# Second expert's gate/up weight loads issued block by block in the first MoE pair

A Trainium2 kernel in raw Bass, reviewed for correctness before it was run.

## The reference

~~~python
import jax, jax.numpy as jnp
from jax import lax
import numpy as np
D_MODEL = 1024
BATCH = 1
SEQ = 256
DEPTH = 1
DEC_BATCH = 8
DEC_SEQ = 1
PAST_LEN = 2048
PAGE_SIZE = 128
GLA_HEADS = 4
GLA_KEY_WIDTH = D_MODEL // 2
GLA_VAL_WIDTH = D_MODEL
GLA_DK = GLA_KEY_WIDTH // GLA_HEADS
GLA_DV = GLA_VAL_WIDTH // GLA_HEADS
GLA_GATE_RANK = 16
GLA_GATE_TAU = 16.0
GLA_CHUNK = 64
RG_WIDTH = D_MODEL
RG_BLOCKS = 8
RG_BLOCK_W = RG_WIDTH // RG_BLOCKS
CONV_W = 4
RG_C = 8.0
N_BRANCH = 2
N_IN = 2 * GLA_KEY_WIDTH + 2 * GLA_VAL_WIDTH + GLA_GATE_RANK + RG_WIDTH + N_BRANCH * D_MODEL
N_EXPERTS = 32
TOP_K = 4
D_EXPERT = D_MODEL
SWIGLU_LIMIT = 7.0
SWIGLU_ALPHA = 1.702
MOE_BLOCK = 128
DEEPNORM_ALPHA = (2.0 * DEPTH) ** 0.25
DEEPNORM_BETA = (8.0 * DEPTH) ** -0.25
LN_EPS = 1e-5
kernel_name = 'gla_rglru_moe_deepnorm_step'
def _layernorm(x, g, b):
    xf = x.astype(jnp.float32)
    mu = jnp.mean(xf, axis=-1, keepdims=True)
    var = jnp.mean(jnp.square(xf - mu), axis=-1, keepdims=True)
    return ((xf - mu) * lax.rsqrt(var + LN_EPS) * g.astype(jnp.float32) + b.astype(jnp.float32)).astype(x.dtype)
def _gla(q, k, v, log_a, s0):
    n_b, s_len, n_h, _ = q.shape
    dv = v.shape[-1]
    c = min(GLA_CHUNK, s_len)
    n_chunks = -(-s_len // c)
    pad = n_chunks * c - s_len
    def to_chunks(t):
        t = jnp.pad(t, ((0, 0), (0, pad), (0, 0), (0, 0)))
        return t.reshape(n_b, n_chunks, c, n_h, t.shape[-1]).transpose(1, 0, 3, 2, 4)
    mask = jnp.tril(jnp.ones((c, c), dtype=bool))
    def step(state, chunk):
        qc, kc, vc, gc = chunk
        b = jnp.cumsum(gc, axis=2)
        b_last = b[:, :, -1:, :]
        q_e = qc * jnp.exp(b)
        k_e = kc * jnp.exp(-b)
        scores = jnp.where(mask, jnp.einsum('bhtd,bhsd->bhts', q_e, k_e), 0.0)
        o = jnp.einsum('bhts,bhsv->bhtv', scores, vc) + jnp.einsum('bhtd,bhdv->bhtv', q_e, state)
        state = jnp.exp(b_last)[:, :, 0, :, None] * state + jnp.einsum('bhsd,bhsv->bhdv', kc * jnp.exp(b_last - b), vc)
        return state, o
    s_final, o = lax.scan(step, s0, (to_chunks(q), to_chunks(k), to_chunks(v), to_chunks(log_a)))
    o = o.transpose(1, 0, 3, 2, 4).reshape(n_b, n_chunks * c, n_h, dv)[:, :s_len]
    return o, s_final
def _rglru_scan(a, bx, h0):
    def combine(l, r):
        a_l, b_l = l
        a_r, b_r = r
        return a_l * a_r, a_r * b_l + b_r
    a_cum, h = lax.associative_scan(combine, (a, bx), axis=1)
    h = h + a_cum * h0[:, None, :]
    return h, h[:, -1]
def _token_mixers(x, s_gla, h0, conv_buf, w_in, gla_w_a2, gla_b_a, gla_norm_g, rg_conv_w, rg_conv_b,
                  rg_w_a, rg_b_a, rg_w_x, rg_b_x, rg_lambda, b_merge, w_branch, w_o):
    f32 = jnp.float32
    n_b, s_len, _ = x.shape
    proj = jnp.einsum('bsd,dn->bsn', x, w_in)
    cuts = (GLA_KEY_WIDTH, 2 * GLA_KEY_WIDTH, 2 * GLA_KEY_WIDTH + GLA_VAL_WIDTH,
            2 * GLA_KEY_WIDTH + 2 * GLA_VAL_WIDTH, 2 * GLA_KEY_WIDTH + 2 * GLA_VAL_WIDTH + GLA_GATE_RANK,
            2 * GLA_KEY_WIDTH + 2 * GLA_VAL_WIDTH + GLA_GATE_RANK + RG_WIDTH)
    q, k, v, g_out, a_low, xr, merge = jnp.split(proj, cuts, axis=-1)
    q = q.astype(f32).reshape(n_b, s_len, GLA_HEADS, GLA_DK) * (GLA_DK ** -0.5)
    k = k.astype(f32).reshape(n_b, s_len, GLA_HEADS, GLA_DK)
    v = v.astype(f32).reshape(n_b, s_len, GLA_HEADS, GLA_DV)
    log_a = jax.nn.log_sigmoid((a_low @ gla_w_a2 + gla_b_a).astype(f32)) / GLA_GATE_TAU
    o, s_gla_new = _gla(q, k, v, log_a.reshape(n_b, s_len, GLA_HEADS, GLA_DK), s_gla.astype(f32))
    mu = jnp.mean(o, axis=-1, keepdims=True)
    var = jnp.mean(jnp.square(o - mu), axis=-1, keepdims=True)
    o = (o - mu) * lax.rsqrt(var + LN_EPS) * gla_norm_g.astype(f32).reshape(GLA_HEADS, GLA_DV)
    o = o.reshape(n_b, s_len, GLA_VAL_WIDTH) * jax.nn.silu(g_out.astype(f32))
    conv_in = jnp.concatenate([conv_buf.astype(xr.dtype), xr], axis=1)
    xc = rg_conv_b.astype(f32) + sum(conv_in[:, j:j + s_len].astype(f32) * rg_conv_w[j].astype(f32)
                                     for j in range(CONV_W))
    conv_new = conv_in[:, s_len:]
    xb = xc.reshape(n_b, s_len, RG_BLOCKS, RG_BLOCK_W)
    r = jax.nn.sigmoid(jnp.einsum('bsnc,ncd->bsnd', xb, rg_w_a.astype(f32)).reshape(n_b, s_len, RG_WIDTH) + rg_b_a)
    i = jax.nn.sigmoid(jnp.einsum('bsnc,ncd->bsnd', xb, rg_w_x.astype(f32)).reshape(n_b, s_len, RG_WIDTH) + rg_b_x)
    log_a_rg = -RG_C * r * jax.nn.softplus(-rg_lambda.astype(f32))
    a = jnp.exp(log_a_rg)
    bx = jnp.sqrt(-jnp.expm1(2.0 * log_a_rg)) * (i * xc)
    h, h_new = _rglru_scan(a, bx, h0.astype(f32))
    gate_gla, gate_rg = jnp.split(jax.nn.sigmoid((merge + b_merge).astype(f32)), N_BRANCH, axis=-1)
    merged = (gate_gla * jnp.einsum('bsv,vd->bsd', o.astype(x.dtype), w_branch[0])
              + gate_rg * jnp.einsum('bsv,vd->bsd', h.astype(x.dtype), w_branch[1]))
    out = jnp.einsum('bsd,de->bse', merged.astype(x.dtype), w_o)
    return out, s_gla_new, h_new, conv_new
def _moe(x2d, router_w, router_b, moe_w_gu, moe_b_gu, moe_w_down, moe_b_down):
    f32 = jnp.float32
    n_tok, d = x2d.shape
    m = n_tok * TOP_K
    logits = jnp.dot(x2d.astype(f32), router_w.astype(f32)) + router_b.astype(f32)
    top_val, top_idx = lax.top_k(logits, TOP_K)
    top_w = jax.nn.softmax(top_val, axis=-1)
    flat_e = top_idx.reshape(-1).astype(jnp.int32)
    flat_tok = jnp.repeat(jnp.arange(n_tok, dtype=jnp.int32), TOP_K)
    flat_w = top_w.reshape(-1)
    order = jnp.argsort(flat_e)
    e_sorted = flat_e[order]
    counts = jnp.bincount(flat_e, length=N_EXPERTS).astype(jnp.int32)
    padded = (counts + MOE_BLOCK - 1) // MOE_BLOCK * MOE_BLOCK
    start_sorted = jnp.cumsum(counts) - counts
    ends_pad = jnp.cumsum(padded)
    start_pad = ends_pad - padded
    dest = start_pad[e_sorted] + jnp.arange(m, dtype=jnp.int32) - start_sorted[e_sorted]
    n_blocks = -(-m // MOE_BLOCK) + N_EXPERTS
    n_rows = n_blocks * MOE_BLOCK
    row_tok = jnp.full((n_rows,), n_tok, jnp.int32).at[dest].set(flat_tok[order])
    row_w = jnp.zeros((n_rows,), f32).at[dest].set(flat_w[order])
    block_e = jnp.minimum(jnp.searchsorted(ends_pad, jnp.arange(n_blocks, dtype=jnp.int32) * MOE_BLOCK, side='right'),
                          N_EXPERTS - 1)
    x_pad = jnp.concatenate([x2d, jnp.zeros((1, d), x2d.dtype)], axis=0)
    def expert_block(args):
        e, tok = args
        xb = x_pad[tok]
        hgu = xb @ moe_w_gu[e] + moe_b_gu[e]
        gate, up = hgu[:, :D_EXPERT], hgu[:, D_EXPERT:]
        gate = jnp.minimum(gate, SWIGLU_LIMIT)
        up = jnp.clip(up, -SWIGLU_LIMIT, SWIGLU_LIMIT)
        act = (up + 1.0) * gate * jax.nn.sigmoid(SWIGLU_ALPHA * gate)
        return act @ moe_w_down[e] + moe_b_down[e]
    out = lax.map(expert_block, (block_e, row_tok.reshape(n_blocks, MOE_BLOCK)))
    y = jnp.zeros((n_tok + 1, d), f32).at[row_tok].add(row_w[:, None] * out.reshape(n_rows, d).astype(f32))
    return y[:n_tok].astype(x2d.dtype)
def _decoder_layer(x, s_gla, h0, conv_buf, ln1_g, ln1_b, w_in, gla_w_a2, gla_b_a, gla_norm_g, rg_conv_w,
                   rg_conv_b, rg_w_a, rg_b_a, rg_w_x, rg_b_x, rg_lambda, b_merge, w_branch, w_o, ln2_g, ln2_b,
                   router_w, router_b, moe_w_gu, moe_b_gu, moe_w_down, moe_b_down):
    mix, s_gla_new, h_new, conv_new = _token_mixers(
        x, s_gla, h0, conv_buf, w_in, gla_w_a2, gla_b_a, gla_norm_g, rg_conv_w, rg_conv_b,
        rg_w_a, rg_b_a, rg_w_x, rg_b_x, rg_lambda, b_merge, w_branch, w_o)
    x = _layernorm(DEEPNORM_ALPHA * x + mix, ln1_g, ln1_b)
    n_b, s_len, d = x.shape
    ffn = _moe(x.reshape(n_b * s_len, d), router_w, router_b, moe_w_gu, moe_b_gu, moe_w_down, moe_b_down)
    x = _layernorm(DEEPNORM_ALPHA * x + ffn.reshape(n_b, s_len, d), ln2_g, ln2_b)
    return x, s_gla_new, h_new, conv_new
def setup_inputs(seed: int = 0) -> dict:
    key = jax.random.key(seed)
    ks = jax.random.split(key, 32)
    f32 = jnp.float32
    L, D, E, F = DEPTH, D_MODEL, N_EXPERTS, D_EXPERT
    def nrm(k, shape, scale):
        return jax.random.normal(k, shape, f32) * scale
    u = jax.random.uniform(ks[17], (L, RG_WIDTH), f32, 0.9, 0.999)
    s = u ** (1.0 / RG_C)
    rg_lambda = jnp.log(s) - jnp.log1p(-s)
    return {
        'x_prompt': nrm(ks[0], (BATCH, SEQ, D), 1.0),
        'x_sample': nrm(ks[1], (DEC_BATCH, DEC_SEQ, D), 1.0),
        'state_gla': nrm(ks[2], (L, DEC_BATCH, GLA_HEADS, GLA_DK, GLA_DV), 0.1),
        'state_rglru': nrm(ks[3], (L, DEC_BATCH, RG_WIDTH), 0.5),
        'state_conv': nrm(ks[4], (L, DEC_BATCH, CONV_W - 1, RG_WIDTH), 1.0),
        'ln1_g': 1.0 + nrm(ks[5], (L, D), 0.02),
        'ln1_b': nrm(ks[6], (L, D), 0.02),
        'w_in': nrm(ks[7], (L, D, N_IN), D ** -0.5),
        'gla_w_a2': nrm(ks[8], (L, GLA_GATE_RANK, GLA_KEY_WIDTH), GLA_GATE_RANK ** -0.5),
        'gla_b_a': nrm(ks[9], (L, GLA_KEY_WIDTH), 0.1),
        'gla_norm_g': 1.0 + nrm(ks[10], (L, GLA_VAL_WIDTH), 0.02),
        'rg_conv_w': nrm(ks[11], (L, CONV_W, RG_WIDTH), CONV_W ** -0.5),
        'rg_conv_b': nrm(ks[12], (L, RG_WIDTH), 0.02),
        'rg_w_a': nrm(ks[13], (L, RG_BLOCKS, RG_BLOCK_W, RG_BLOCK_W), RG_BLOCK_W ** -0.5),
        'rg_b_a': nrm(ks[14], (L, RG_WIDTH), 0.02),
        'rg_w_x': nrm(ks[15], (L, RG_BLOCKS, RG_BLOCK_W, RG_BLOCK_W), RG_BLOCK_W ** -0.5),
        'rg_b_x': nrm(ks[16], (L, RG_WIDTH), 0.02),
        'rg_lambda': rg_lambda,
        'b_merge': nrm(ks[18], (L, N_BRANCH * D), 0.02),
        'w_branch': nrm(ks[19], (L, N_BRANCH, GLA_VAL_WIDTH, D), GLA_VAL_WIDTH ** -0.5),
        'w_o': nrm(ks[20], (L, D, D), D ** -0.5 * DEEPNORM_BETA),
        'ln2_g': 1.0 + nrm(ks[21], (L, D), 0.02),
        'ln2_b': nrm(ks[22], (L, D), 0.02),
        'router_w': nrm(ks[23], (L, D, E), D ** -0.5),
        'router_b': nrm(ks[24], (L, E), 0.01),
        'moe_w_gu': nrm(ks[25], (L, E, D, 2 * F), D ** -0.5),
        'moe_b_gu': nrm(ks[26], (L, E, 2 * F), 0.02),
        'moe_w_down': nrm(ks[27], (L, E, F, D), F ** -0.5 * DEEPNORM_BETA),
        'moe_b_down': nrm(ks[28], (L, E, D), 0.02),
    }
def reference(x_prompt, x_sample, state_gla, state_rglru, state_conv, ln1_g, ln1_b, w_in, gla_w_a2, gla_b_a,
              gla_norm_g, rg_conv_w, rg_conv_b, rg_w_a, rg_b_a, rg_w_x, rg_b_x, rg_lambda, b_merge, w_branch, w_o,
              ln2_g, ln2_b, router_w, router_b, moe_w_gu, moe_b_gu, moe_w_down, moe_b_down):
    n_prompt = x_prompt.shape[0]
    xp, xs = x_prompt, x_sample
    gla_p, rg_p, conv_p, gla_s, rg_s, conv_s = [], [], [], [], [], []
    for layer in range(DEPTH):
        params = (ln1_g[layer], ln1_b[layer], w_in[layer], gla_w_a2[layer], gla_b_a[layer], gla_norm_g[layer],
                  rg_conv_w[layer], rg_conv_b[layer], rg_w_a[layer], rg_b_a[layer], rg_w_x[layer], rg_b_x[layer],
                  rg_lambda[layer], b_merge[layer], w_branch[layer], w_o[layer], ln2_g[layer], ln2_b[layer],
                  router_w[layer], router_b[layer], moe_w_gu[layer], moe_b_gu[layer], moe_w_down[layer],
                  moe_b_down[layer])
        xp, g_new, h_new, c_new = _decoder_layer(
            xp, jnp.zeros((n_prompt, GLA_HEADS, GLA_DK, GLA_DV), jnp.float32),
            jnp.zeros((n_prompt, RG_WIDTH), jnp.float32),
            jnp.zeros((n_prompt, CONV_W - 1, RG_WIDTH), x_prompt.dtype), *params)
        gla_p.append(g_new)
        rg_p.append(h_new)
        conv_p.append(c_new)
        xs, g_new, h_new, c_new = _decoder_layer(
            xs, state_gla[layer], state_rglru[layer], state_conv[layer], *params)
        gla_s.append(g_new)
        rg_s.append(h_new)
        conv_s.append(c_new)
    return (xp, xs, jnp.stack(gla_p), jnp.stack(rg_p), jnp.stack(conv_p),
            jnp.stack(gla_s), jnp.stack(rg_s), jnp.stack(conv_s))
_drawn_inputs = setup_inputs
def setup_inputs(seed=0):
    import zlib
    import numpy as np
    out = dict(_drawn_inputs(seed))
    spreads = {}
    factors = {'gla_norm_g': 5.151,
     'rg_b_a': 8.0,
     'rg_b_x': 7.833,
     'b_merge': 8.0,
     'ln2_g': 7.534,
     'ln2_b': 7.758,
     'moe_b_gu': 8.0,
     'moe_b_down': 6.101,
     'router_b': 3.344}
    for name, (base, spread) in spreads.items():
        noise = np.random.default_rng([zlib.crc32(name.encode()), seed]).standard_normal(out[name].shape)
        drawn = base * np.exp(spread * noise) if base else spread * noise
        out[name] = __import__('jax').numpy.asarray(drawn.astype(out[name].dtype))
    for name, factor in factors.items():
        out[name] = (out[name] * factor).astype(out[name].dtype)
    return out
~~~

## The kernel before

This version passed the check below.

Parts that the change does not touch are left out, as marked.

~~~python
import itertools
from contextlib import ExitStack
import concourse.bass as bass
from concourse import mybir
F32 = mybir.dt.float32
BF16 = mybir.dt.bfloat16
F32R = mybir.dt.float32r
I32 = mybir.dt.int32
ALU = mybir.AluOpType
ACT = mybir.ActivationFunctionType
AX_X = mybir.AxisListType.X
P = 128
D = 1024
NB = D // P
SEQ, DEC = 256, 8
T = SEQ + DEC
H, DK, DV = 4, 128, 256
CH = 64
NCH = SEQ // CH
RANK = 16
CW = 4
CIN = CW - 1 + SEQ + DEC * CW
COUT = CIN - (CW - 1)
E = 32
SPLITS = 3
CAP = 64
PAIRS = E // 2
PASSES = -(-T // CAP)
MIDDLE = 5
F = D
ALPHA = 2.0 ** 0.25
EPS = 1e-5
LIMIT, SWISH = 7.0, 1.702
TILES = [(0, P), (P, P), (2 * P, DEC)]
NT = len(TILES)
FAR = 4096.0
WCOL = 256
SLOT = NB * T
PACK = {}
# ... lines 40 to 45 left out
NPACK = _at
Y_BLOCKS = (range(4), range(4, 6), range(6, NB))
OUT_CONVP, OUT_CONVS, OUT_HP, OUT_HS = 0, 24, 24 + 192, 24 + 192 + 8
NOUT = OUT_HS + NB * DEC
# ... lines 50 to 64 left out
def build(nc, xT, w_in, w_branch, w_o, gla_w_a2, rg_w_a, rg_w_x, state_gla, pack, b_gu, ln2_g, ln2_b,
          router_b, w_gu, w_down, b_down, y_prompt, y_sample, gla_prompt, gla_sample, small):
    jobs = mixer_jobs()
    job = {n: i for i, n in enumerate(jobs)}
# ... lines 69 to 88 left out
    NSPLIT = len(split_jobs)
    NX = NSPLIT - 3 * NB
    split_of = {n: p for p, n in enumerate(split_jobs)}
    M0 = split_of["m0"]
    with ExitStack() as ctx:
        def sb(name, shape, dt=F32):
            return ctx.enter_context(nc.sbuf_tensor(name, shape, dt))
        def ps(name, shape):
            return ctx.enter_context(nc.psum_tensor(name, shape, F32))
        def sem(name):
            return ctx.enter_context(nc.semaphore(name))
        gu_at = -(-nc.sbuf_base // 32) * 32
        gu_w = sb("gu_w", [P, NB, 2 * F])
        dn_w = sb("dn_w", [P, NB, D])
        ring = dn_w[:, :, :].rearrange("p (s a) n -> p s (a n)", a=2).rearrange("p s (k n) -> p s k n", n=WCOL)
        gate_w = gu_w[:, 7, :].rearrange("p (w n d) -> p w n d", w=2, n=NB)
        dstate = [gu_w[:, 5 + i // 2, (i % 2) * D:(i % 2 + 1) * D] for i in range(4)]
        x_in = sb("x_in", [P, NB, T])
        WB = NB * P
# ... lines 108 to 123 left out
        HALF = H * T
# ... lines 125 to 135 left out
        vT = blocks(slot(9), NB)
        spare = gu_w[:, 5:7, :].rearrange("p a n -> p (a n)")
        za = blocks(slot(1, 224, HALF), H)
        bc = za
# ... lines 140 to 154 left out
        rw_b = slot(9, 1800, NB * E).rearrange("p (k e) -> p k e", k=NB)
        ln2 = gu_w[:, 0, :].rearrange("p (a n) -> p a n", a=2)
        dn_odd = [blocks(slot(5, 0, 4 * D), 4), blocks(slot(3, 0, 2 * D), 2), blocks(slot(0, 0, 2 * D), 2)]
        odd_blocks = [(0, i) for i in range(4)] + [(1, 0), (1, 1), (2, 0), (2, 1)]
        yacc = blocks(slot(4), NB)
        xg = blocks(slot(2, 0, NB * 2 * CAP), NB)
        HF = F // 2
# ... lines 162 to 171 left out
        b3 = slot(1, 1024, F).bitcast(BF16)[0:3 * E, :]
        braw = gu_w[0:3 * E, 4, :]
        y2 = slot(0, 0, NT * D).rearrange("p (t n) -> p t n", t=NT)
        consts = sb("consts", [P, NPACK])
# ... lines 176 to 219 left out
        QD = D // 4
# ... lines 221 to 231 left out
        NRX = (PASSES + 1) * E
# ... lines 233 to 242 left out
        GATE, UP, DOWN, ACTT = (pool4[:, i, :] for i in range(4))
        GATH, SCAT, SCAT2 = ub, ob, ub
        GATE1, UP1 = ob[:, 0, :], ob[:, 1, :]
        MID = [ob[:, 0, :], ob[:, 1, :], ub[:, 0, :], ub[:, 1, :]]
        FIN = [[ub[:, 0, :], ub[:, 1, :]], [ob[:, 0, :], ob[:, 1, :]]]
        FIND, SUMD = DOWN[:, 0:QD], GATE[:, 0:2]
        DOWN_EVEN, DOWN_LAST = GATE, [UP[:, 0:QD], ACTT[:, 0:QD]]
# ... lines 250 to 279 left out
        small_done = sem("small_done")
        gu_in = [sem(f"gu_in{k}") for k in range(NB // 2)]
        dn_even_in = [sem(f"dn_even_in{q}") for q in range(NB // 4)]
        dn_odd_in = [sem(f"dn_odd_in{i}") for i in range(3)]
        dn_one_in, gu_one_in = sem("dn_one_in"), sem("gu_one_in")
        dn_cols_in = [[sem(f"dn_cols_in{s}{i}") for i in range(2)] for s in range(2)]
        cols_done = sem("cols_done")
        gu_used, dn_used = sem("gu_used"), sem("dn_used")
        braw_in, b3_step, oh_ready = sem("braw_in"), sem("b3_step"), sem("oh_ready")
        eo_last = [sem(f"eo_last{i}") for i in range(2)]
# ... lines 290 to 315 left out
            i = tile_of[split_jobs[p]][0]
            eng.wait_ge(tile_in[i % 4], 16 * (i // 4 + 1))
        class Steps:
            def __init__(self, eng, s):
                self.eng, self.s, self.n, self.base = eng, s, 0, 0
            def done(self, ins):
                ins.then_inc(self.s, 1)
                self.n += 1
            def settle(self):
                self.eng.wait_ge(self.s, self.base + self.n)
        def moe_loops(eng, body, amid=None, last=PAIRS - 1):
            with eng.Fori(1, MIDDLE if amid else PAIRS // 2) as pair:
                body(pair, pair)
            if amid:
                amid()
                with eng.Fori(MIDDLE, PAIRS // 2) as pair:
                    body(pair, pair)
            eng.wait_ge(flag_done, 1)
            over = eng.value_load(flag[0:1, 0:1], min_val=0, max_val=1)
            with eng.If(over == 1):
                with eng.Fori(0, PASSES - 1) as turn:
                    with eng.Fori(PAIRS // 2, PAIRS - 1) as pair:
                        body(turn * PAIRS + pair, pair)
                    body(turn * PAIRS + (PAIRS - 1), PAIRS - 1)
                    with eng.Fori(0, PAIRS // 2) as pair:
                        body(turn * PAIRS + PAIRS + pair, pair)
            rest = over * ((PASSES - 1) * PAIRS)
            with eng.Fori(PAIRS // 2, last) as pair:
                body(rest + pair, pair)
            return rest + last
        block = ctx.enter_context(nc.Block())
        @block.sync
        def _(sp):
            def load_gu(k, e):
                rows = w_gu[0, e, k // 2 * 2 * P:(k // 2 + 1) * 2 * P, :].rearrange("(p a) n -> p a n", a=2)
                sp.dma_start(gu_w[:, k, :], rows[:, k % 2, :]).then_inc(gu_in[k // 2], 16)
            def load_two(k, e):
                sp.dma_start(gu_w[:, 2 * k:2 * k + 2, :], w_gu[0, bass.ds(e, 1), 2 * k * P:(2 * k + 2) * P, :]
                             .rearrange("e (p a) n -> (e p) a n", a=2)).then_inc(gu_in[k], 16)
            def down_rows(e, q):
                return w_down[0, bass.ds(e, 1), 4 * q * P:(4 * q + 4) * P, :].rearrange("e (p a) n -> (e p) a n", a=4)
            def load_even(q, e):
                sp.dma_start(dn_w[:, 4 * q:4 * q + 4, :], down_rows(e, q)).then_inc(dn_even_in[q], 16)
            def load_first(i):
                own = slice(i % 2 * 2, i % 2 * 2 + 2)
                sp.dma_start(dn_w[:, 2 * i:2 * i + 2, :], down_rows(0, i // 2)[:, own, :]).then_inc(dn_even_in[i // 2], 16)
            def load_odd(i, e):
                rows = (down_rows(e, 0), down_rows(e, 1)[:, 0:2, :], down_rows(e, 1)[:, 2:4, :])[i]
                sp.dma_start(dn_odd[i], rows).then_inc(dn_odd_in[i], 16)
            def load_one(half):
                own = slice(2 * half, 2 * half + 2)
                sp.dma_start(dn_odd[0][:, own, :], down_rows(1, 0)[:, own, :]
                             ).then_inc((dn_odd_in[0], dn_one_in)[half], 16)
            def load_x(half):
                own = slice(4 * half, 4 * half + 4)
                sp.dma_start(x_raw[:, own, :], xT[:, own, :]).then_inc(x_landed[half], 16)
            load_x(0)
            for i, (name, b, matrix, col) in enumerate(tiles):
                if i >= 4:
                    sp.wait_ge(w_lo, 2 * (i - 4) + 2)
                sp.dma_start(ring[:, i % 4, :, :],
                             matrix[:, col:col + WCOL].rearrange("(k p) n -> p k n", p=P)).then_inc(tile_in[i % 4], 16)
                if i == 0:
                    load_x(1)
                if i == 2:
                    sp.wait_ge(pads_set, 2)
                    sp.dma_start(low_w[:, :, 0:RANK], w_in[0, :, low0:low0 + RANK].rearrange("(k p) n -> p k n", p=P)
                                 ).then_inc(low_in, 16)
                    for j in range(4):
                        sp.dma_start(a2[32 * j:32 * j + RANK, :], gla_w_a2[0]).then_inc(a2_in, 16)
                    sp.dma_start(consts[:, :], pack).then_inc(pack_in, 16)
                if name == "wo" and b == 0:
                    wait_drained(sp, f"ot{NB - 1}")
                    sp.dma_start(x_res, xT).then_inc(x_again, 16)
                    wait_drained(sp, f"b1{NB - 1}")
                    load_one(0)
                if i == len(tiles) - 5:
                    wait_filled(sp, f"i{NB - 1}")
                    load_gu(7, 0)
                    sp.wait_ge(b3_step, 3)
                    load_gu(4, 0)
                    sp.wait_ge(od_full, DEC)
                    for b in range(4):
                        sp.wait_ge(dst_out[b], 32)
                    load_gu(5, 0)
                    load_gu(6, 0)
                if i == 3:
                    for part in range(3):
                        sp.dma_start(braw[part * E:(part + 1) * E, :], b_gu[0]).then_inc(braw_in, 16)
                if i == 3:
                    sp.dma_start(gate_w[:, 0, :, :], rg_w_a[0].rearrange("n c d -> c n d")).then_inc(gate_in, 16)
                    sp.dma_start(gate_w[:, 1, :, :], rg_w_x[0].rearrange("n c d -> c n d")).then_inc(gate_in, 16)
            for i in range(len(tiles) - 4, len(tiles)):
                sp.wait_ge(w_lo, 2 * i + 2)
                load_first(i % 4)
                if i == len(tiles) - 4:
                    wait_drained(sp, f"b0{NB - 1}")
                    load_odd(1, 1)
                    wait_filled(sp, f"b0{NB - 1}")
                    load_gu(3, 0)
            for p in range(SPLITS):
                wait_filled(sp, f"wo{NB - SPLITS + p}")
                load_gu((split_of[f"wo{NB - SPLITS + p}"]) % SPLITS, 0)
            wait_drained(sp, f"wo{NB - 1}")
            load_one(1)
            sp.wait_ge(lgt_full, 1)
            load_odd(2, 1)
            def next_gu(n, e):
                for k in range(NB // 2):
                    sp.wait_ge(gu_used, n * NB + 2 * k + 2 - NB)
                    load_two(k, e)
            def next_dn(n, e, odd):
                for i, used in enumerate((4, 6, 8) if odd else (4, 8)):
                    sp.wait_ge(dn_used, n * NB + used - 2 * NB)
                    (load_odd if odd else load_even)(i, e)
            def body(it, pair):
                for j in range(2):
                    e = j if pair is PAIRS - 1 else pair * 2 + 2 + j
                    next_gu(it * 2 + 2 + j, e)
                    next_dn(it * 2 + 2 + j, e, j)
            for k in range(2):
                rows = w_gu[0, 1, 0:2 * P, :].rearrange("(p a) n -> p a n", a=2)
                sp.wait_ge(gu_used, k + 1)
                sp.dma_start(gu_w[:, k, :], rows[:, k, :]).then_inc((gu_in[0], gu_one_in)[k], 16)
            for k in range(1, NB // 2):
                sp.wait_ge(gu_used, 2 * k + 2)
                load_two(k, 1)
            next_gu(2, 2)
            next_dn(2, 2, 0)
            next_dn(3, 3, 1)
            next_gu(3, 3)
            n = moe_loops(sp, body, last=PAIRS - 2) * 2 + 2
            for j in range(2):
                next_gu(n + j, E - 2 + j)
            next_dn(n, E - 2, 0)
            sp.wait_ge(dn_used, n * NB + 4 - NB)
            load_odd(0, E - 1)
            sp.wait_ge(dn_used, n * NB)
            for s in range(2):
                for i in range(2):
                    cols = slice(s * HF, (s + 1) * HF)
                    sp.dma_start(dn_odd[1 + i][:, :, cols], down_rows(E - 1, 1)[:, 2 * i:2 * i + 2, cols]
                                 ).then_inc(dn_cols_in[s][i], 16)
            sp.wait_ge(gu_used, (n + 1) * NB + 1)
            for i, row in enumerate((ln2_g, ln2_b)):
                sp.dma_start(ln2[:, i, :], row.partition_broadcast(P).rearrange("p a e -> p (a e)")).then_inc(ln2_in, 16)
            sp.wait_ge(y2_done, 1)
            sp.dma_start(y_prompt[0, 0:P, :], y2[:, 0, :]).then_inc(stored, 16)
            for s in range(2):
                cols = slice(s * HF, (s + 1) * HF)
                sp.wait_ge(y2_done, s + 2)
                sp.dma_start(y_prompt[0, P:SEQ, cols], y2[:, 1, cols]).then_inc(stored, 16)
            sp.wait_ge(stored, 16 * 7)
        @block.gpsimd
        def _(pool):
            g = nc.gpsimd
            g.memset(ident[:, :], 0.0).then_inc(pool_c, 1)
            g.memset(keep[:, :], 1.0).then_inc(pool_c, 1)
            g.iota(iota[:, :], pattern=[[1, CAP]], base=0, channel_multiplier=0,
                   allow_small_or_imprecise_dtypes=True).then_inc(pool_c, 1)
            pool.wait_ge(pool_c, 4)
            g.affine_select(out=ident[:, :], in_=ident[:, :], compare_op=ALU.not_equal, fill=1.0, base=0,
                            pattern=[[-1, P]], channel_multiplier=1).then_inc(pool_c, 1)
            g.affine_select(out=before[:, :], in_=ones[:, :], compare_op=ALU.is_gt, fill=0.0, base=0,
                            pattern=[[1, P]], channel_multiplier=-1).then_inc(pool_c, 1)
            for c in range(2):
                pool.wait_ge(pool_c, 6 + c)
                g.affine_select(out=causal[c * CH:(c + 1) * CH, :], in_=ones[c * CH:(c + 1) * CH, 0:CH],
                                compare_op=ALU.is_ge, fill=0.0, base=0, pattern=[[1, CH]],
                                channel_multiplier=-1).then_inc(pool_c, 1)
            pool.wait_ge(pool_c, 8)
            g.memset(keep[:, 0:SEQ:CH], 0.0).then_inc(pool_c, 1)
            g.memset(keep[:, SEQ:T], 0.0).then_inc(pool_c, 1)
            for part in range(3):
                pool.wait_ge(pool_c, 10 + part)
                g.iota(which[part * E:(part + 1) * E, :], pattern=[[0, CAP]], base=0, channel_multiplier=1,
                       allow_small_or_imprecise_dtypes=True).then_inc(pool_c, 1)
            pool.wait_ge(pool_c, 13)
            g.iota(eid[:, 0:E], pattern=[[1, E]], base=0, channel_multiplier=0,
                   allow_small_or_imprecise_dtypes=True).then_inc(pool_c, 1)
            pool.wait_ge(pool_c, 14)
            g.memset(eid[:, E:E + 1], 0.0).then_inc(pool_c, 1)
            pool.dma_start(rb[:, :], router_b.partition_broadcast(P).rearrange("p a e -> p (a e)")).then_inc(rb_in, 16)
            for name in ("kt0", "kt1", "kd", "sc"):
                wait_filled(pool, name)
            pool.wait_ge(gla_in, 5)
            for b in range(4):
                pool.dma_start(dstate[b].rearrange("p (h v) -> p h v", h=H),
                               state_gla[0, b].rearrange("h p v -> p h v")).then_inc(dst_in[b], 16)
            pool.wait_ge(pool_c, 15)
            def state_load(b):
                i = b % 4
                pool.wait_ge(dst_out[i], 16)
                pool.dma_start(dstate[i].rearrange("p (h v) -> p h v", h=H),
                               state_gla[0, b].rearrange("h p v -> p h v")).then_inc(dst_in[i], 16)
            for b in range(4):
                pool.wait_ge(d_done, b + 1)
                pool.wait_ge(od_full, b + 1)
                pool.dma_start(gla_sample[0, b].rearrange("h p v -> p h v"),
                               dstate[b].rearrange("p (h v) -> p h v", h=H)).then_inc(dst_out[b], 16)
                if b:
                    state_load(b + 3)
            state_load(7)
            for b in range(4, DEC):
                pool.wait_ge(d_done, b + 1)
                pool.wait_ge(od_full, b + 1)
                pool.dma_start(gla_sample[0, b].rearrange("h p v -> p h v"),
                               dstate[b % 4].rearrange("p (h v) -> p h v", h=H)).then_inc(dst_out[b % 4], 16)
            pool.wait_ge(s_done, NCH * H)
            pool.dma_start(gla_prompt[0, 0].rearrange("h p v -> p h v"), Sg[:, :, :]).then_inc(stored_early, 16)
            pool.wait_ge(small_done, 4)
            pool.dma_start(small, outs[:, :]).then_inc(stored_early, 16)
            pool.wait_ge(b_done, 2)
            pool.dma_start(bdn, b_down[0]).then_inc(bdn_in, 16)
            wait_drained(pool, f"wo{NB - 1}")
            pool.wait_ge(cdw_done, 3)
            g.tensor_copy(yacc, affine[:, NB:2 * NB].unsqueeze(2).to_broadcast([P, NB, T])).then_inc(yacc_set, 1)
            pool.wait_ge(stored_early, 32)
            for i in range(4):
                pool.wait_ge(dst_out[i], 32)
            for j in range(4):
                for i, row in enumerate((ln2_g, ln2_b)):
                    pool.dma_start(ln2d[32 * j:32 * j + DEC, i, :],
                                   row[:, j * QD:(j + 1) * QD].partition_broadcast(DEC).rearrange("p a e -> p (a e)")
                                   ).then_inc(ln2d_in, 16)
        @block.tensor
        def _(pe):
            mm = nc.tensor.matmul
            def project(name, stage=0):
                p = split_of[name]
                pe.wait_ge(w_hi, p + 1)
                if p:
                    pe.wait_ge(w_lo, p + 1)
                open_job(pe, name)
                h, l = wh[p % SPLITS], wl[p % SPLITS]
                if p == 0:
                    for k in range(NB):
                        pe.wait_ge(x_lo, k + 1)
                        for i in range(2):
                            mm(bank(name)[:, 0:T], h[:, k, :], operands[0][i][k], start=(k == 0 and i == 0), stop=False)
                    pe.wait_ge(w_lo, 1)
                    for k in range(NB):
                        last = mm(bank(name)[:, 0:T], l[:, k, :], xh[:, k, :], start=False, stop=(k == NB - 1))
                    last.then_inc(fl(name), 1)
                    return
                for k in range(NB):
                    if name in ("b10", "b00", "wo0"):
# ... lines 563 to 730 left out
                              stop=(k >= 4), skip_group_check=True)
                return last
            def turn_y(s):
                own = Y_BLOCKS[s]
                for t, (first, rows) in enumerate(TILES):
                    name = f"yt{t}{s}"
                    turn(name, [(bank(name)[0:rows, c * P:(c + 1) * P], yT[:, n, first:first + rows])
                                for c, n in enumerate(own)])
            def keep_clock(count):
                for i in range(count):
                    mm(ub[:, 1, 0:T], ident[:, :], consts[:, 0:T], start=True, stop=True)
            for n in range(6):
                project(f"wo{n}", 3)
            logits(range(4))
            turn_y(0)
            project("wo6", 3)
            turn_y(1)
            project("wo7", 3)
            logits(range(4, 7))
            wait_drained(pe, "wo7")
            turn_y(2)
            logits(range(7, NB)).then_inc(lgt_full, 1)
            pe.wait_ge(lgt_read, 1)
            open_job(pe, "lg")
            for t, (first, rows) in enumerate(TILES):
                last = mm(bank("lg")[0:rows, t * E:(t + 1) * E], lgs[:, first:first + rows], stack[:, :],
                          start=True, stop=True)
            last.then_inc(fl("lg"), 1)
            keep_clock(6)
            pe.wait_ge(sel_done, 2)
            open_job(pe, "rk")
            for t in range(NT):
                for s in range(t + 1):
                    mm(bank("rk")[:, t * E:(t + 1) * E], (before16 if s == t else ones16)[:, :], sel16[:, s, :],
                       start=(s == 0), stop=(s == t))
            for s in range(NT):
                last = mm(bank("rk")[:, NT * E:(NT + 1) * E], ones16[:, :], sel16[:, s, :], start=(s == 0), stop=(s == NT - 1))
            last.then_inc(fl("rk"), 1)
            keep_clock(1)
            pe.wait_ge(y_norm, NT)
            def gather_tile(half, t, start):
                rows = slice(0, P) if t < 2 else slice(32 * half, 32 * half + DEC)
                for c in range(4):
                    n = 4 * half + c
                    yield mm(GATH[:, half, c * P:(c + 1) * P], ytok[rows, t, n // 2 * 2 * P + n % 2:(n // 2 + 1) * 2 * P:2],
                             pick[rows, t, :], start=(start and c == 0), stop=False, skip_group_check=True)
            def gather_decode(start):
                for last in itertools.chain(*zip(gather_tile(0, 2, start[0]), gather_tile(1, 2, start[1]))):
                    pass
                return last
            def gather(half, then):
                for t in range(2):
                    for last in gather_tile(half, t, False):
                        pass
                last.then_inc(then, 1)
            def turn_weights(done, out=SCAT[:, 0, :]):
                for t, (first, rows) in enumerate(TILES):
                    last = nc.tensor.transpose(out[:, first:first + rows], wpick[0:rows, t, :],
                                               ident[0:rows, 0:rows])
                last.then_inc(done, 1)
            for t in range(2):
                pe.wait_ge(pick0, t + 1)
                for last in gather_tile(0, t, t == 0):
                    pass
            pe.wait_ge(picked, 1)
            gather_decode((False, True)).then_inc(gath0, 1)
            for name in ("yt12", "yt22", "lg", "rk"):
                wait_drained(pe, name)
            def final_rows(out, s, first, rows):
                for c in range(4):
                    mm(out[:, c * P:(c + 1) * P], yacc[:, 4 * s + c, first:first + rows], ident[:, :],
                       start=(c == 0), stop=False, is_transpose=True)
            def quarters(gate, up):
                return [((gate, up)[f // 2][f % 2 * CAP:(f % 2 + 1) * CAP, :], slice(f * HF, (f + 1) * HF))
                        for f in range(4)]
            def turn_act(n):
                pe.wait_ge(act_ready, n + 1)
                for c in range(4):
                    last = nc.tensor.transpose(ACTT[:, c * P:(c + 1) * P],
                                               act_s[:, c * P:(c + 1) * P], ident[:, :])
                last.then_inc(act_tr, 1)
            def down(n, it, odd, out=DOWN, act_rows=act_t, own=range(NB), first=False):
                pe.wait_ge(actt_ready, n + 1)
                if out is DOWN:
                    pe.wait_ge(eo_ready, n + 1)
                for k in own:
                    place, row = odd_blocks[k]
                    if odd:
                        pe.wait_ge(dn_odd_in[place], it * 16 + 16)
                        if first and k == 2:
                            pe.wait_ge(dn_one_in, 16)
                    else:
                        pe.wait_ge(dn_even_in[k // 4], it * 16 + 32)
                    block = dn_odd[place][:, row, :] if odd else dn_w[:, k, :]
                    for s in range(2):
                        last = mm(out[s * CAP:(s + 1) * CAP, :], act_rows[:, k % 4, k // 4 * CAP:(k // 4 + 1) * CAP],
                                  block[:, s * HF:(s + 1) * HF], start=(k == 0), stop=(k == NB - 1))
                    last.then_inc(dn_used, 1)
            def expert_bias(n):
                pe.wait_ge(gu_read, n + 1)
                pe.wait_ge(oh_ready, n + 1)
                for out, cols in quarters(GATE, UP):
                    mm(out, oh[:, :], b3[:, cols], start=True, stop=False)
            def first_pair():
                expert_bias(0)
                for k in range(NB):
                    if k == 4:
                        gather(1, gath0)
                    pe.wait_ge((xg0_act, xg0_dve)[k // 4], k % 4 + 1)
                    pe.wait_ge(gu_in[k // 2], 32)
                    for out, cols in quarters(GATE, UP):
                        last = mm(out, xg[:, k, 0:CAP], gu_w[:, k, cols], start=False, stop=(k == NB - 1))
                    last.then_inc(gu_used, 1)
                for k in range(NB):
                    if k == 4:
                        pe.wait_ge(oh_ready, 2)
                        for out, cols in quarters(GATE1, UP1):
                            mm(out, oh[:, :], b3[:, cols], start=False, stop=False)
                        turn_act(0)
                    pe.wait_ge(gu_in[k // 2], 48)
                    if k == 1:
                        pe.wait_ge(gu_one_in, 16)
                    for out, cols in quarters(GATE1, UP1):
                        last = mm(out, xg[:, k, CAP:2 * CAP], gu_w[:, k, cols], start=(k == 0), stop=(k == NB - 1))
                    last.then_inc(gu_used, 1)
                down(0, 0, 0)
                turn_act(1)
                pe.wait_ge(picked, 2)
                pe.wait_ge(scat_read, 1)
                gather_decode((True, True))
                for half in range(2):
                    gather(half, gath_done)
                pe.wait_ge(wpicked, 1)
                pe.wait_ge(gclip, 2)
                pe.wait_ge(gu_read, 3)
                turn_weights(scat_done)
                down(1, 0, 1, first=True)
            def amid():
                banks = iter(range(2 * NB + 1))
                def mid_bank():
                    m = next(banks)
                    if m >= 4:
                        pe.wait_ge(mid_read, m - 3)
                    return MID[m % 4]
                pe.wait_ge(scat_read, MIDDLE * 5 - 3)
                out = mid_bank()
                for t, (first, rows) in enumerate(TILES):
                    last = nc.tensor.transpose(out[0:E, first:first + rows], wtx[0:rows, t, 0:E], ident[0:rows, 0:rows])
                last.then_inc(mid_full, 1)
                pe.wait_ge(xg_ready, MIDDLE)
                for n in range(NB):
                    out = mid_bank()
                    for t, (first, rows) in enumerate(TILES):
                        own = slice(0, P) if t < 2 else slice(n // 4 * 32, n // 4 * 32 + DEC)
                        last = nc.tensor.transpose(out[:, first:first + rows], ytok[own, t, n * P:(n + 1) * P],
                                                   ident[own, own])
                    last.then_inc(mid_full, 1)
                pe.wait_ge(bdn_in, 16)
                pe.wait_ge(mid_read, 1)
                for n in range(NB):
                    mm(mid_bank()[:, 0:T], bdn[:, n * P:(n + 1) * P], wT, start=True, stop=True).then_inc(mid_full, 1)
                pe.wait_ge(mid_read, 2 * NB + 1)
            def up_products(n, j, blocks_):
                for k in blocks_:
                    pe.wait_ge(gu_in[k // 2], n * 16 + 32)
                    for out, cols in quarters(GATE, UP):
                        last = mm(out, xg[:, k, j * CAP:(j + 1) * CAP], gu_w[:, k, cols],
                                  start=False, stop=(k == NB - 1))
                    last.then_inc(gu_used, 1)
            def add_former(it):
                pe.wait_ge(eo_ready, it * 2 + 1)
                for d in range(4):
                    if d == 2:
                        expert_bias(it * 2 + 1)
                        turn_act(it * 2)
                    pe.wait_ge(scat_read, it * 5 - 3 + max(d - 1, 0))
                    for x in range(2):
                        last = mm((SCAT, SCAT2)[d % 2][:, x, 0:T], eo[:, (2 * d + x) * P:(2 * d + x + 1) * P],
                                  swT, start=True, stop=True)
                    last.then_inc(scat_done, 1)
            def body(it, pair):
                n = it * 2
                pe.wait_ge(xg_ready, it)
                expert_bias(n)
                up_products(n, 0, range(NB))
                add_former(it)
                down(n, it, 0)
                up_products(n + 1, 1, range(NB))
                pe.wait_ge(picked, it + 2)
                pe.wait_ge(scat_read, it * 5 + 1)
                gather_decode((True, True))
                gather(0, gath_done)
                turn_act(n + 1)
                gather(1, gath_done)
                pe.wait_ge(wpicked, it + 1)
                turn_weights(scat_done)
                down(n + 1, it, 1)
            def last_pair(it):
                n = it * 2
                pe.wait_ge(xg_ready, it)
                expert_bias(n)
                up_products(n, 0, range(NB))
                pe.wait_ge(scat_read, it * 5 - 3)
                for t in range(2):
                    for s in range(2):
                        final_rows(FIN[t][s], s, t * P, P)
                pe.wait_ge(eo_ready, it * 2 + 1)
                for c in range(NB):
                    row, col = c // 2 * 32, c % 2 * P
                    mm(FIND[row:row + DEC, col:col + P], yacc[:, c, SEQ:T], ident[:, :],
                       start=(c % 2 == 0), stop=False, skip_group_check=True)
                expert_bias(n + 1)
                turn_act(n)
                for t in range(2):
                    for s in range(2):
                        sum_rows(t, s, False)
                for q in range(4):
                    sum_decode(q, False)
                up_products(n + 1, 1, range(4))
                pe.wait_ge(wpicked, it + 1)
                pe.wait_ge(actt_ready, n + 1)
                turn_weights(scat_last, ACTT)
                up_products(n + 1, 1, range(4, NB))
                pe.wait_ge(gclip, n + 2)
                down(n, it, 0, out=DOWN_EVEN, own=range(4))
                pe.wait_ge(swt_last, 1)
                turn_act(n + 1)
                down(n, it, 0, out=DOWN_EVEN, own=range(4, NB))
                pe.wait_ge(gu_read, n + 3)
                pe.wait_ge(actt_ready, n + 2)
                pe.wait_ge(dn_odd_in[0], it * 16 + 16)
                for k in range(4):
                    for s in range(2):
                        last_cols(k, s)
                for i in range(2):
                    pe.wait_ge(dn_cols_in[0][i], 16)
                    for k in (4 + 2 * i, 5 + 2 * i):
                        last = last_cols(k, 0)
                last.then_inc(cols_done, 1)
                pe.wait_ge(dn_cols_in[1][0], 16)
                for k in (4, 5):
                    last_cols(k, 1)
# ... lines 973 to 1248 left out
        def _(v):
            me = Steps(v, dve)
            V = nc.vector
# ... lines 1252 to 1657 left out
            def clip(n, gate, up):
                v.wait_ge(gu_used, n * NB + NB)
                ts(gbuf, gate, LIMIT, None, ALU.min).then_inc(gclip, 1)
                ts(ubuf, up, LIMIT, -LIMIT, ALU.min, ALU.max).then_inc(gu_read, 1)
# ... lines 1662 to 1706 left out
            STEP = 2
# ... lines 1708 to 1772 left out
_NAMES = ("xT", "w_in", "w_branch", "w_o", "gla_w_a2", "rg_w_a", "rg_w_x", "state_gla", "pack", "moe_b_gu",
          "ln2_g", "ln2_b", "router_b", "moe_w_gu", "moe_w_down", "moe_b_down")
_OUTS = (("y_prompt", (1, SEQ, D)), ("y_sample", (DEC, 1, D)), ("gla_prompt", (1, 1, H, DK, DV)),
         ("gla_sample", (1, DEC, H, DK, DV)), ("small", (P, NOUT)))
def kernel(**inputs):
# ... lines 1778 to 1802 left out
    for name in _NAMES:
        a = np.ascontiguousarray(x[name])
        arrays[f"in_{name}"] = a
        args.append(nc.dram_tensor(f"in_{name}", a.shape, mybir.dt.from_np(a.dtype), kind="ExternalInput").ap())
    for name, shape in _OUTS:
        args.append(nc.dram_tensor(f"out_{name}", shape, F32, kind="ExternalOutput").ap())
# ... lines 1809 to 1821 left out
~~~

## The change

The first MoE pair streams expert 1's gate/up weights into `gu_w` as expert 0's products free its blocks. The change issues all these loads one 1 MiB block at a time, each as soon as expert 0 has used that block, instead of waiting for two blocks and loading them together for blocks 2 to 7. Even blocks report on `gu_in[k // 2]`, so the 16-per-expert count there stays valid for later pairs. Odd blocks report on `gu_one_in`, and the tensor engine waits for a rising count on it.

~~~diff
--- before.py
+++ after.py
@@ -432,15 +432,12 @@
                 for j in range(2):
                     e = j if pair is PAIRS - 1 else pair * 2 + 2 + j
                     next_gu(it * 2 + 2 + j, e)
                     next_dn(it * 2 + 2 + j, e, j)
-            for k in range(2):
-                rows = w_gu[0, 1, 0:2 * P, :].rearrange("(p a) n -> p a n", a=2)
+            for k in range(NB):
+                rows = w_gu[0, 1, k // 2 * 2 * P:(k // 2 + 1) * 2 * P, :].rearrange("(p a) n -> p a n", a=2)
                 sp.wait_ge(gu_used, k + 1)
-                sp.dma_start(gu_w[:, k, :], rows[:, k, :]).then_inc((gu_in[0], gu_one_in)[k], 16)
-            for k in range(1, NB // 2):
-                sp.wait_ge(gu_used, 2 * k + 2)
-                load_two(k, 1)
+                sp.dma_start(gu_w[:, k, :], rows[:, k % 2, :]).then_inc((gu_in[k // 2], gu_one_in)[k % 2], 16)
             next_gu(2, 2)
             next_dn(2, 2, 0)
             next_dn(3, 3, 1)
             next_gu(3, 3)
@@ -847,10 +844,10 @@
                         for out, cols in quarters(GATE1, UP1):
                             mm(out, oh[:, :], b3[:, cols], start=False, stop=False)
                         turn_act(0)
                     pe.wait_ge(gu_in[k // 2], 48)
-                    if k == 1:
-                        pe.wait_ge(gu_one_in, 16)
+                    if k % 2:
+                        pe.wait_ge(gu_one_in, 16 * (k // 2 + 1))
                     for out, cols in quarters(GATE1, UP1):
                         last = mm(out, xg[:, k, CAP:2 * CAP], gu_w[:, k, cols], start=(k == 0), stop=(k == NB - 1))
                     last.then_inc(gu_used, 1)
                 down(0, 0, 0)
~~~

## The check

The check is the build for the chip, then a run in the instruction-level simulator with its race detector on. The run must end, and the outputs must be finite and agree with the reference within bounds. The ways it can end:

A. it passes
B. a data race: two accesses to the same memory (SBUF, PSUM or DRAM) that nothing orders, a PSUM bank conflict among them
C. a semaphore race: a wait that different increments can meet, or an increment or clear that is not ordered with a wait and can change what the wait sees
D. deadlock or hang: instructions wait on each other for ever, whether the build finds the cycle, the simulator stops, or the run times out
E. NaN or inf turns up in an output or on the way
F. wrong values: finite, but they differ from the reference by more than the check allows
G. a read of memory that was never written or still holds another tile's data, or an access out of bounds
H. the build refuses the kernel: no space, an operand or instruction that the hardware rules do not allow, or a check of the builder such as low-precision accumulation
I. the chip stops the program with an error

## The review, before the run

**Buffer reuse in `gu_w`.** Each new load is preceded by `sp.wait_ge(gu_used, k + 1)`. The PE increments `gu_used` on the last matmul of block k in `first_pair`, so expert 0 has finished reading block k before it is overwritten. The earlier tenants of these rows (`gate_w`, `dstate`, `braw` among them) were already displaced by expert 0's `load_gu` calls. Safe.

**Layout.** The source rows are `k // 2 * 2 * P:(k // 2 + 1) * 2 * P` with `(p a) n -> p a n`, and `rows[:, k % 2, :]` is taken. That matches `load_gu`, and it puts the same data in the same place as `load_two(k, 1)` did. Shapes are [128, 2048] on both sides. Safe.

**Counts on `gu_in`.** Expert 0 leaves each of the four at 32, from two `load_gu` calls. The new loop adds 16 from the even block, giving 48, and the PE waits for 48. `next_gu(2, 2)` then adds 16, giving 64, and `up_products` for n = 2 waits for `2 * 16 + 32 = 64`. The load for expert 2 waits for `gu_used >= 10 + 2k`, which is after both expert-1 blocks of pair k were consumed. Increments on each `gu_in` from one expert to the next are therefore separated by a wait. Safe.

**Deadlock.** The sync engine needs `gu_used` 1 to 8, and all eight come from expert 0's loop, which waits on no expert-1 load. Final counts reach every threshold: `gu_one_in` ends at 64, and the last wait is for 64. Safe.

**Counts on `gu_one_in`.** This place deserves the least trust. Before, one DMA incremented the semaphore and one wait asked for 16. Now the DMAs for k = 1, 3, 5, 7 all increment it, and the PE waits for 16, 32, 48 and 64 in turn through `pe.wait_ge(gu_one_in, 16 * (k // 2 + 1))`.

For 16 to mean "block 1 has landed", block 3's DMA must not be able to add anything before block 1 is complete. Its only gates are `gu_used >= 3` for k = 2 and `gu_used >= 4` for itself. Both are satisfied by expert 0's k = 2 and k = 3 products.

The PE reaches its first `gu_one_in` wait only after all eight expert-0 products. By then the sync engine may have issued all four odd loads, with no wait on `gu_one_in` or `gu_in` between them. Up to four DMAs can be in flight on one semaphore.

Issuing from one queue does not close this. The Trainium skill's "DMA: Bandwidth & Descriptors" page says completion is not FIFO per issuing engine. It also warns that two in-flight DMAs sharing a semaphore can satisfy an intermediate threshold before the first has fully landed. For example, 8 engine completions from block 1 plus 8 from block 3 reach 16 while half of block 1 is missing. The same holds at 32 and 48; only 64 is unambiguous.

The extra wait `gu_in[k // 2] >= 48` covers only the even block of the pair, so it says nothing about the odd one.

The rest of the visible code avoids this pattern. `dn_cols_in[s][i]` gives four consecutive loads four semaphores, `dn_one_in` separates the second half-load, and `tile_in[i % 4]` is reused only after `w_lo` proves consumption. Expert 0's paired loads share `gu_in` but are awaited only at their total of 32. Nothing in the passing version shows the detector accepting queue order as completion order.

The underlying hazard is also a possible PE read of `gu_w[:, 1, :]` while its DMA writes, so a data-race report is conceivable. The direct fault is a threshold that different increments can meet. With the simulator's likely completion order, the values would probably come out correct.

**Numerics and PSUM.** The matmul order, `start` and `stop` flags, and banks are unchanged. No new uninitialised read appears if the loads have landed.

Chances: A 11%, B 7%, C 78%, D 1%, E 0.5%, F 1%, G 0.5%, H 0.5%, I 0.5%.

Forecast: C

## The result

The version failed with a semaphore race.

~~~text
SemaphoreRace: PE (I-3431) waits for semaphore $196 gu_one_in >= 16, which can be met by SP (I-184) (incremented it to 16) and also by SP (I-192) (incremented it to 48): on hardware the wait may pass after either.
~~~

## The repair

A later version passed the same check. Against the failing version:

~~~diff
--- before.py
+++ after.py
@@ -275,19 +275,19 @@
         y_stat, y_var, y_std, y_rs, y_norm = (sem(n) for n in ("y_stat", "y_var", "y_std", "y_rs", "y_norm"))
         pick0 = sem("pick0")
         cdw_done, gath0, xg0_act, xg0_dve = (sem(n) for n in ("cdw_done", "gath0", "xg0_act", "xg0_dve"))
         mid_full, mid_read, yacc_set = sem("mid_full"), sem("mid_read"), sem("yacc_set")
         lg_done, ex_done, sel_done, flag_done = (sem(n) for n in ("lg_done", "ex_done", "sel_done", "flag_done"))
         small_done = sem("small_done")
         gu_in = [sem(f"gu_in{k}") for k in range(NB // 2)]
         dn_even_in = [sem(f"dn_even_in{q}") for q in range(NB // 4)]
         dn_odd_in = [sem(f"dn_odd_in{i}") for i in range(3)]
-        dn_one_in, gu_one_in = sem("dn_one_in"), sem("gu_one_in")
+        dn_one_in, gu_one_in = sem("dn_one_in"), [sem(f"gu_one_in{k}") for k in range(NB // 2)]
         dn_cols_in = [[sem(f"dn_cols_in{s}{i}") for i in range(2)] for s in range(2)]
         cols_done = sem("cols_done")
         gu_used, dn_used = sem("gu_used"), sem("dn_used")
         braw_in, b3_step, oh_ready = sem("braw_in"), sem("b3_step"), sem("oh_ready")
         eo_last = [sem(f"eo_last{i}") for i in range(2)]
         dec_rows, dec_sums, dec_var, dec_std, dec_done, ln2d_in = (
             sem(n) for n in ("dec_rows", "dec_sums", "dec_var", "dec_std", "dec_done", "ln2d_in"))
         lgt_full, lgt_read = sem("lgt_full"), sem("lgt_read")
         swt_last, last_full, scat_last = (sem(n) for n in ("swt_last", "last_full", "scat_last"))
@@ -430,19 +430,19 @@
                     (load_odd if odd else load_even)(i, e)
             def body(it, pair):
                 for j in range(2):
                     e = j if pair is PAIRS - 1 else pair * 2 + 2 + j
                     next_gu(it * 2 + 2 + j, e)
                     next_dn(it * 2 + 2 + j, e, j)
             for k in range(NB):
                 rows = w_gu[0, 1, k // 2 * 2 * P:(k // 2 + 1) * 2 * P, :].rearrange("(p a) n -> p a n", a=2)
                 sp.wait_ge(gu_used, k + 1)
-                sp.dma_start(gu_w[:, k, :], rows[:, k % 2, :]).then_inc((gu_in[k // 2], gu_one_in)[k % 2], 16)
+                sp.dma_start(gu_w[:, k, :], rows[:, k % 2, :]).then_inc((gu_in[k // 2], gu_one_in[k // 2])[k % 2], 16)
             next_gu(2, 2)
             next_dn(2, 2, 0)
             next_dn(3, 3, 1)
             next_gu(3, 3)
             n = moe_loops(sp, body, last=PAIRS - 2) * 2 + 2
             for j in range(2):
                 next_gu(n + j, E - 2 + j)
             next_dn(n, E - 2, 0)
             sp.wait_ge(dn_used, n * NB + 4 - NB)
@@ -840,19 +840,19 @@
                     last.then_inc(gu_used, 1)
                 for k in range(NB):
                     if k == 4:
                         pe.wait_ge(oh_ready, 2)
                         for out, cols in quarters(GATE1, UP1):
                             mm(out, oh[:, :], b3[:, cols], start=False, stop=False)
                         turn_act(0)
                     pe.wait_ge(gu_in[k // 2], 48)
                     if k % 2:
-                        pe.wait_ge(gu_one_in, 16 * (k // 2 + 1))
+                        pe.wait_ge(gu_one_in[k // 2], 16)
                     for out, cols in quarters(GATE1, UP1):
                         last = mm(out, xg[:, k, CAP:2 * CAP], gu_w[:, k, cols], start=(k == 0), stop=(k == NB - 1))
                     last.then_inc(gu_used, 1)
                 down(0, 0, 0)
                 turn_act(1)
                 pe.wait_ge(picked, 2)
                 pe.wait_ge(scat_read, 1)
                 gather_decode((True, True))
                 for half in range(2):
~~~

## Why

**The fault.** The new loop in the sync engine puts the loads of blocks 1, 3, 5 and 7 on one semaphore: `.then_inc((gu_in[k // 2], gu_one_in)[k % 2], 16)`. The tensor engine then reads progress from that shared count: `pe.wait_ge(gu_one_in, 16 * (k // 2 + 1))`, which asks for 16, 32, 48 and 64. An intermediate threshold of this kind names one load only if the loads complete in order, and nothing makes them do so.

**Order of events.** `first_pair` runs all eight of expert 0's products before its first wait on `gu_one_in`. Those products raise `gu_used` to 8. The only gate on each new load is `sp.wait_ge(gu_used, k + 1)`, which needs at most 8. The sync engine may therefore issue all four odd loads before the tensor engine asks for 16. No wait between them looks at `gu_one_in` or `gu_in`.

**The message.** The loop emits a wait and a DMA for each k. Taking one instruction number for each, the DMA of k = 1 at I-184 is followed by the DMAs of k = 2, 3, 4 and 5 at I-186, I-188, I-190 and I-192. So I-184 is block 1's load, bringing the count to 16 in the run. I-192 is block 5's load, bringing it to 48, the third odd load. The wait at I-3431 asks for 16, the threshold of block 1. The tool says that either load's increment can meet it, so passing the wait does not prove that block 1 has landed. The companion wait `pe.wait_ge(gu_in[k // 2], 48)` does not help, because it covers only the even block.

**The repair.** It has three edits, and all belong to the cure:
- `gu_one_in` becomes a list of four semaphores.
- The load increments `gu_one_in[k // 2]`.
- The tensor engine waits for `gu_one_in[k // 2]` to reach 16.

Each semaphore now has one DMA and one full-count wait, so 16 can be reached only when that block's load is complete. This removes the ambiguity itself and does not merely quiet the checker. The loads stay split block by block and gain no extra wait between them. The later version passed the same check.

**What was already sound.** Each `gu_in` semaphore stands at 32 before its even load is issued, because the tensor engine has waited for 32 before raising `gu_used`. It goes to 48 with one load. The next load on it comes from `next_gu(2, 2)`, whose gate is `gu_used` of 10 + 2k for pair k. That count follows both of expert 1's products on the pair. The repair rightly leaves these counts and gates alone.

**Not settled.** The message does not say why the tool names block 5's load and not block 3's, which the code leaves equally unordered with the wait. It reports only the wait for 16; that the waits for 32 and 48 are open to the same ambiguity follows from the code, but whether the tool would report them is not shown. Whether the simulated values were right is not shown.

## On a chip

Harm is possible on a chip: the Trainium skill's "DMA: Bandwidth & Descriptors" page says that a DMA's engines finish independently, and that an intermediate count can be filled by a later DMA sharing the semaphore, with stale reads observed on trn2. Here the tensor engine could then multiply expert 1's tokens by rows of block 1 that still hold expert 0's weights, with no error raised. This rests on that page and the code; the failing version was not run on a chip.

## The review in hindsight

The forecast was right, and so was the cause. The deciding step was to ask what else could raise `gu_one_in` before the wait for 16, and to compare the gates of the loads with the tensor engine's position: "Up to four DMAs can be in flight on one semaphore." The gates `gu_used >= k + 1` are all met by expert 0's products, which precede the first `gu_one_in` wait in code order.

The review also checked that the other wait, `gu_in[k // 2] >= 48`, covers only the even block, and that issuing from one queue gives no completion order. Its worked example pairs block 1 with block 3, while by the instruction count the tool names block 5. That is the same fault, and the review's statement about four loads in flight covers it. No real flaw affects the conclusion.

## What to carry to other kernels

When a change splits one load into several, check whether several DMAs now increment one semaphore while a consumer waits for intermediate multiples of 16. Check whether the next DMA on that semaphore can be issued before the earlier count has been waited for, and if it can, whether the wait asks for the total of all loads that may be in flight. A gate that says one load's destination is free does not by itself show that an earlier load into another destination has completed. Giving each load in flight its own semaphore removed the race here and left the loads free to overlap.
